# A change to a kernel

A Trainium2 kernel in raw Bass. Each change is traced through the code before it is run; then its result is given, and at the end why.

## The inputs

From the reference program:

~~~python
D_MODEL = 1024
BATCH = 1
SEQ = 256
DEPTH = 1
SSM_EXPAND = 1
D_INNER = SSM_EXPAND * D_MODEL
SSM_HEAD_DIM = 64
SSM_HEADS = D_INNER // SSM_HEAD_DIM
SSM_GROUPS = 4
D_STATE = 128
CONV_K = 4
CONV_DIM = D_INNER + 2 * SSM_GROUPS * D_STATE
SSD_CHUNK = 128
DT_MIN = 1e-3
DT_MAX = 1e-1
NSA_HEAD_DIM = 64
NSA_HEADS = D_MODEL // NSA_HEAD_DIM
NSA_GROUPS = 4
NSA_REP = NSA_HEADS // NSA_GROUPS
NSA_WIDTH = NSA_HEADS * NSA_HEAD_DIM
NSA_KV_WIDTH = NSA_GROUPS * NSA_HEAD_DIM
CMP_BLOCK = 32
CMP_STRIDE = 16
CMP_HIDDEN = 2 * NSA_HEAD_DIM
SEL_BLOCK = 64
SEL_TOPN = 8
WINDOW = 256
Q_BLOCK = 64
N_EXPERTS = 32
TOP_K = 4
D_EXPERT = D_MODEL
SWIGLU_ALPHA = 1.702
SWIGLU_LIMIT = 7.0
NORM_EPS = 1e-5
IN_WIDTHS = (
    D_INNER,
    CONV_DIM,
    SSM_HEADS,
    NSA_WIDTH,
    NSA_KV_WIDTH, NSA_KV_WIDTH,
    NSA_KV_WIDTH, NSA_KV_WIDTH,
    NSA_KV_WIDTH, NSA_KV_WIDTH,
    3 * NSA_HEADS,
    2 * D_MODEL,
)
IN_DIM = int(sum(IN_WIDTHS))
~~~

The reference program's inputs, by name, type and shape:

~~~text
x: float32 [1, 256, 1024]
mix_norm_w: float32 [1, 1024]
w_in: float32 [1, 1024, 7744]
conv_w: float32 [1, 4, 2048]
conv_b: float32 [1, 2048]
dt_bias: float32 [1, 16]
a_log: float32 [1, 16]
d_skip: float32 [1, 16]
ssm_norm_w: float32 [1, 1024]
cmp_pos_k: float32 [1, 32, 64]
cmp_w1_k: float32 [1, 2048, 128]
cmp_w2_k: float32 [1, 128, 64]
cmp_pos_v: float32 [1, 32, 64]
cmp_w1_v: float32 [1, 2048, 128]
cmp_w2_v: float32 [1, 128, 64]
w_branch_ssm: float32 [1, 1024, 1024]
w_branch_nsa: float32 [1, 1024, 1024]
w_out: float32 [1, 1024, 1024]
ffn_norm_w: float32 [1, 1024]
router_w: float32 [1, 1024, 32]
router_b: float32 [1, 32]
w_gate_up: float32 [1, 32, 1024, 2048]
b_gate_up: float32 [1, 32, 2048]
w_down: float32 [1, 32, 1024, 1024]
b_down: float32 [1, 32, 1024]
final_norm_w: float32 [1024]
~~~

## The kernel

This version passes the check below. Parts that the changes do not touch are left out, as marked.

~~~python
from contextlib import ExitStack
import concourse.bass as bass
from concourse import mybir
F32 = mybir.dt.float32
I32 = mybir.dt.int32
U32 = mybir.dt.uint32
F32R = mybir.dt.float32r
BF16 = mybir.dt.bfloat16
ALU = mybir.AluOpType
ACT = mybir.ActivationFunctionType
AX = mybir.AxisListType
P = 128
D = 1024
SEQ = 256
T = SEQ // P
KT = D // P
HEADS = 16
GROUPS = 4
# ... lines 19 to 22 left out
EXPERTS = 32
# ... lines 24 to 26 left out
CAP = 64
RING = 12
STREAM = 4
SPLITS = 3
SLOT = 2048
# ... lines 32 to 40 stand in the diff
UNITS = ([("xbc", m) for m in range(8)] + [("small", 0), ("kc", 0), ("vc", 0), ("ks", 0), ("kw", 0),
         ("w1k", 0), ("w1v", 0), ("vs", 0), ("vw", 0)] + [("q", m) for m in range(4)]
         + [("z", m) for m in range(4)] + [("mg", m) for m in range(8)]
         + [("bs", m) for m in range(4)] + [("bn", m) for m in range(4)] + [("wo", m) for m in range(4)])
NU = len(UNITS)
SPLIT_UNITS = [u for u, (kind, _) in enumerate(UNITS) if kind not in ("w1k", "w1v")]
POOL_UNITS = [u for n, u in enumerate(SPLIT_UNITS) if UNITS[u][0] in ("mg", "bs")]
def token_order():
    u = {x: n for n, x in enumerate(UNITS)}
    out = []
    def unit(kind, m=0):
# ... lines 52 to 119 left out
    first, last = out.index(("GR", 0)), out.index(("PT", 15))
# ... lines 121 to 131 left out
def hybrid_block(nc, x, mix_norm_w, w_in, conv_w, conv_b, dt_bias, a_log, d_skip, ssm_norm_w,
# ... lines 133 to 135 left out
    with ExitStack() as ctx:
        def sb(name, shape, dt=F32):
            return ctx.enter_context(nc.sbuf_tensor(name, shape, dt))
        def sem(name):
            return ctx.enter_context(nc.semaphore(name))
        def part(t, off, *dims):
            n = 1
            for d in dims:
                n *= d
            names = "abcde"[:len(dims)]
            rank = len(t.shape) - 1
            flat = t[:] if rank == 1 else t[:].rearrange(
                "p " + " ".join("wxyz"[:rank]) + " -> p (" + " ".join("wxyz"[:rank]) + ")")
            v = flat[:, off:off + n]
            if len(dims) == 1:
                return v
            return v.rearrange("p (" + " ".join(names) + ") -> p " + " ".join(names),
                               **{c: d for c, d in zip(names[1:], dims[1:])})
        def at_place(name, shape, place, dt=F32R):
            return nc.alloc_sbuf_tensor_at(name, shape, dt, offset=place)
        ring_at = -(-nc.sbuf_base // 32) * 32
        ring = sb("ring", [P, RING, SLOT])
# ... lines 158 to 163 stand in the diff
        zs_at = -(-nc.sbuf_base // 32) * 32
        ZS = sb("ZS", [P, 8, SEQ])
        xdt_at = -(-nc.sbuf_base // 32) * 32
        XDT = sb("XDT", [P, 3 * D])
# ... lines 168 to 175 left out
        qt_at = -(-nc.sbuf_base // 32) * 32
        QT = sb("QT", [P, 8, SEQ])
        kd_at = -(-nc.sbuf_base // 32) * 32
        KD = sb("KD", [P, 2, GROUPS, SEQ])
# ... lines 180 to 182 left out
        PH = sb("PH", [P, 96])
# ... lines 184 to 206 left out
        NG = sb("NG", [P, T, 48])
        ss = sb("ss", [P, 8])
# ... lines 209 to 219 stand in the diff
        YSL = at_place("YSL", [P, KT, SEQ], yv_at)
        HTHF, HTLF, OTHF, YSHF = [t[:].bitcast(F32) for t in (HTH, HTL, OTH, YSH)]
# ... lines 222 to 228 stand in the diff
        CSR = part(EC, 512, 512)
        BTK = part(ZS, 0, GROUPS, P)
# ... lines 231 to 243 left out
        PTS = part(XDT, 2048, 2, 512)
        MG = GA[:, :, 0:D]
# ... lines 246 to 253 stand in the diff
        WFC = part(PR, 32, KT)
        XTS = part(ZS, 0, KT, 2, CAP)
# ... lines 256 to 259 left out
        ATS = part(HT, 1024, 4, P)
        YSB = part(HT, 1536, 512)
# ... lines 262 to 268 stand in the diff
        CW = CWP[:, :, 0, 0:EXPERTS]
        MSK = at_place("MSK", [P, T, EXPERTS], qt_at + 4 * 1744, BF16)[:]
        MFAR = part(XDT, 768, T, EXPERTS)
# ... lines 272 to 276 left out
        RT = part(XDT, 512, 16, T, 8)
        SQX = part(XC, 2048, T, D)
        SQJ = part(XDT, 0, T, 256)
        RJ = part(ring, 0, T, D)
        IX8 = sb("IX8", [P, T, 8], U32)
# ... lines 282 to 288 stand in the diff
        proj_free = [sem(f"proj_free{i}") for i in range(3)]
        (rows_in, small_in, late_in, const_done, dve_own, act_own, pool_own, hn_ready, ht_full,
# ... lines 291 to 296 left out
         pt_act, pt_dve, pv_full, pv_read, mg_ready, mt_full, mt_ready, x2_ready, ss_ready, sq_root,
         h2_ready, h2t_full, h2t_act, h2t_dve, rt_full, lg_ready, mx_ready, te_ready, msk_ready,
# ... lines 299 to 305 stand in the diff
            "ecs_done m_done cte_done y_full y_read st_full st_ready csr_full csr_ready kcp_ready "
            "hid_act hid_full hid_t3 hid_th hid_ready hvr_ready k2_full k2_ready v2_full v2_ready "
            "gy_ready sq_ready gn_full rb_ready yn_ready cs_full cs_sub cs_exp cp_ready cp_full cp_read "
            "sc_full nm_ready ex_done w_ready p_ready pt_full pt_act pt_dve pv_full pv_read mg_ready "
            "mt_full mt_ready x2_ready ss_ready sq_root h2_ready h2t_full h2t_act h2t_dve rt_full "
            "lg_ready mx_ready te_ready msk_ready rk_full round_ready cwt_full final_in "
# ... lines 312 to 318 stand in the diff
            slot_total[u % STREAM] += 16 * loads[u]
            full_at[u] = slot_total[u % STREAM]
        bank_of, freed, uses = {}, {}, [0] * 3
        n = 0
        for u, (kind, _) in enumerate(UNITS):
# ... lines 324 to 341 left out
        at_unit = {x: n for n, x in enumerate(UNITS)}
        def taken(eng, kind, m=0):
            u = at_unit[(kind, m)]
            eng.wait_ge(proj_free[bank_of[u]], freed[u] + 1)
        def low_ready(eng, i):
            u = SPLIT_UNITS[i]
            done = [w for w in SPLIT_UNITS[:i + 1] if (w in POOL_UNITS) == (u in POOL_UNITS)]
            eng.wait_ge(wl_pool if u in POOL_UNITS else wl_ready, len(done))
        class Own:
            def __init__(self, eng, s):
                self.eng, self.s, self.n = eng, s, 0
            def mark(self, ins):
                self.n += 1
# ... lines 355 to 370 stand in the diff
            for t in range(T):
                sp.dma_start(X[:, t], x[0, P * t:P * t + P]).then_inc(x_in[t], 16)
# ... lines 373 to 376 left out
            for u, (kind, m) in enumerate(UNITS):
                if u == STREAM:
                    sp.dma_start(DTB[:], dt_bias[0].partition_broadcast(P)).then_inc(small_in, 16)
                    sp.dma_start(ALG[:], a_log[0].partition_broadcast(P)).then_inc(small_in, 16)
# ... lines 381 to 384 left out
                    sp.dma_start(W2K[:, 0], cmp_w2_k[0]).then_inc(small_in, 16)
                    sp.dma_start(W2K[:, 1], cmp_w2_k[0]).then_inc(small_in, 16)
                    sp.dma_start(W2V[:], cmp_w2_v[0]).then_inc(small_in, 16)
                    sp.dma_start(RB[:], router_b[0].partition_broadcast(P)).then_inc(small_in, 16)
                if u >= STREAM:
                    if u - STREAM in SPLIT_UNITS:
                        low_ready(sp, SPLIT_UNITS.index(u - STREAM))
                    else:
                        sp.wait_ge(unit_done, u - STREAM + 1)
                full = ring_full[u % STREAM]
                if kind == "small":
                    v = slot_view(u, KT, 64)
                    sp.dma_start(v[:, :, 0:16], w_cols(w_in, OFF_DT, 16)).then_inc(full, 16)
                    sp.dma_start(v[:, :, 16:64], w_cols(w_in, OFF_NG, 48)).then_inc(full, 16)
                elif kind in ("w1k", "w1v"):
                    w1 = cmp_w1_k if kind == "w1k" else cmp_w1_v
                    sp.dma_start(slot_view(u, 16, P), w1[0].rearrange("(k p) n -> p k n", p=P)).then_inc(full, 16)
# ... lines 402 to 405 left out
            def load_gu(e, j, slot):
                src = w_gate_up[0, e, 256 * j:256 * j + 256, :].rearrange("(p k) n -> p (k n)", k=2)
                sp.dma_start(places[slot], src).then_inc(slot_full[slot], 16)
# ... lines 409 to 459 stand in the diff
            sp.wait_ge(stored, 16 * T)
        @block.gpsimd
        def _(pool):
# ... lines 463 to 505 left out
            for kind, k in TOKENS:
# ... lines 507 to 542 left out
                elif kind == "RW":
                    b, nk = k % 3, P * (k // 8 + 1)
                    pool.wait_ge(w_ready, k + 1)
# ... lines 546 to 552 stand in the diff
            own.mark(g.tensor_copy(ONE16[:], ONE[:]))
            own.mark(g.tensor_copy(UST16, UST[:]))
# ... lines 555 to 570 stand in the diff
            for m in range(4):
                cols = slice(256 * m, 256 * m + 256)
                pool.wait_ge(x2_ready, m + 1 if m < 3 else 5)
                g.tensor_tensor(H2[:, :, cols], X[:, :, cols], WFF[:, cols].unsqueeze(1).to_broadcast([P, T, 256]),
                                ALU.mult).then_inc(h2_ready, 1)
            pool.wait_ge(unit_done, NU)
            pool.wait_ge(h2_ready, 4)
# ... lines 578 to 584 left out
        def _(pe):
# ... lines 586 to 599 left out
            def half_unit(u, half):
                kind, m = UNITS[u]
                b = bank_of[u]
                if half == 0:
                    if freed[u]:
                        pe.wait_ge(proj_free[b], freed[u])
                    if kind == "bs" and m == 0:
                        pe.wait_ge(ys_ready, 1)
# ... lines 608 to 614 stand in the diff
                wh, wl = part(WH[i % SPLITS], 0, KT, nco), part(WL[i % SPLITS], 0, KT, nco)
                if half == 0:
                    pe.wait_ge(wh_ready, i + 1)
                passes = [(wh, high), (wh, low), (wl, high)]
                if u == 0:
                    passes = [(wh, high), (wl, high), (wh, low)]
                for n, (w, src) in enumerate(passes):
                    if w is wl and half == 0:
                        low_ready(pe, i)
                    for k in range(KT):
                        if half == 0 and u == 0 and k % 2 == 0 and n != 1:
                            pe.wait_ge(ht_act if n == 0 else ht_low, k // 2 + 1)
                        if half == 0 and n < 2 and k % 2 == 0 and u == at_unit[("wo", 0)]:
                            pe.wait_ge((mt_ready, mt_low)[n], k // 2 + 1)
# ... lines 629 to 634 left out
                if half == 1:
                    ins.then_inc(unit_done, 1)
                elif u == at_unit[("wo", 3)]:
                    ins.then_inc(wo_half, 1)
# ... lines 639 to 643 left out
            for kind, k in TOKENS:
# ... lines 645 to 807 left out
                elif kind == "PV":
# ... lines 809 to 821 left out
                    for y in range(2):
                        for bl in range(t + 1):
                            for hh in range(2):
                                last = y == 1 and bl == t
# ... lines 826 to 863 left out
            def bias(s):
                for c in range(4):
                    mm(psum[64 * (c % 2):64 * (c % 2) + 64, c // 2, :], OHE[0:96, s],
                       BG3[0:96, 512 * c:512 * c + 512], start=True, stop=False)
# ... lines 868 to 875 left out
            def gather(n):
                pe.wait_ge(spr_ready, n)
                for k in range(KT):
                    for t in range(T):
                        first = 256 * (k // 2) + k % 2
                        ins = mm(bank(5 + k // 4, P, off=P * (k % 4)), H2[:, t, first:first + 255:2],
                                 SPR[:, t].rearrange("p a b -> p (a b)"), start=(t == 0), stop=(t == T - 1))
                    if k % 4 == 3:
                        ins.then_inc(xte_full, 1)
            def gate_up(s, j, slot, loads_n):
                pe.wait_ge(slot_full[slot], loads_n)
                w = places[slot]
                for k in (2 * j, 2 * j + 1):
                    for c in range(4):
                        at = 2048 * (k % 2) + 512 * c
                        ins = mm(psum[64 * (c % 2):64 * (c % 2) + 64, c // 2, :], XTS[:, k, s],
                                 w[:, at:at + 512], start=False, stop=(k == KT - 1))
                ins.then_inc(unit_done, 1)
            def down(j, slot, loads_n):
                pe.wait_ge(slot_full[slot], loads_n)
                w = places[slot]
                for hf in range(2):
                    for k in range(2):
                        lhs = ATS[:, 2 * j + k, 64 * hf:64 * hf + 64]
                        for h in range(2):
                            at = 2048 * hf + 1024 * k + 512 * h
                            ins = mm(psum[64 * h:64 * h + 64, 2, :], lhs, w[:, at:at + 512],
                                     start=(j + hf + k == 0), stop=(j == 1 and hf + k == 2))
                ins.then_inc(unit_done, 1)
            def act_turned(n):
                pe.wait_ge(act_ready, n)
                for jb in range(4):
                    first = 256 * (jb // 2) + jb % 2
                    ins = tr(bank(7, 4, P)[:, jb], ABU[:, first:first + 255:2])
                ins.then_inc(at_full, 1)
            def weights_turned():
# ... lines 912 to 914 left out
                ins.then_inc(ct_full, 1)
            def combine(n, s):
                pe.wait_ge(y_ready, n + 1)
                pe.wait_ge(o_read, n * 2 + 1)
                for t in range(T):
                    for h in range(2):
                        r = slice(64 * h, 64 * h + 64)
                        ins = mm(psum[:, 3 + 2 * t + h, :], CTS[r, s, t], YSB[r, :], start=True, stop=True)
                    ins.then_inc(o_full, 1)
            pe.wait_ge(h2_ready, 4)
            gather(1)
            for j in range(GU_U):
                pe.wait_ge(xte_ready, 1 if j < 2 else 2)
                gate_up(0, j, FIRST_SLOT[j], 16)
                if j == 1:
                    pe.wait_ge(cw_ready, 1)
                    for t in range(T):
# ... lines 932 to 977 stand in the diff
            a = nc.scalar.activation
            rows = [(mix_norm_w, 8), (ssm_norm_w, 8), (conv_b, 16), (conv_w, 64), (cmp_pos_k, 16),
                    (cmp_pos_v, 16)]
            at = 0
            for w, nrow in rows:
                flat = w[0] if len(w.shape) == 2 else w[0].rearrange("a b -> (a b)")
                act.dma_start(PR[at:at + nrow, :], flat.rearrange("(a b) -> a b", b=P)).then_inc(rows_in, 16)
# ... lines 985 to 988 left out
            a(part(YV, 0, D), X[:, 0], ACT.Square, accum_out=ss[:, 0:1]).then_inc(ss_ready, 1)
            act.wait_ge(dve_own, 2)
            a(ss[:, 2:4], ss[:, 0:2], ACT.Sqrt).then_inc(sq_root, 1)
            def split(u):
                i = SPLIT_UNITS.index(u)
                act.wait_ge(ring_full[u % STREAM], full_at[u])
                if i >= SPLITS:
                    act.wait_ge(unit_done, SPLIT_UNITS[i - SPLITS] + 1)
                n = KT * (64 if UNITS[u][0] == "small" else 256)
                a(WH[i % SPLITS][:, 0:n], slot_view(u, n), ACT.Copy).then_inc(wh_ready, 1)
# ... lines 999 to 1008 left out
            for kind, k in TOKENS:
                if kind == "W":
                    split(k)
                elif kind == "LD":
                    act.wait_ge(pv_read, 16)
# ... lines 1014 to 1024 stand in the diff
                elif kind == "P":
                    what, m = UNITS[k]
                    if what == "wo":
# ... lines 1028 to 1043 left out
                    act.wait_ge(unit_done, k + 1)
                    if what == "xbc":
                        for f in range(2):
                            ch = 2 * m + f
                            ins = a(XC[:, ch], pv[:, f], ACT.Identity, scale=PH[:, 16 + 48 + ch:16 + 49 + ch],
                                    bias=PH[:, ch:ch + 1])
# ... lines 1050 to 1123 left out
                elif kind == "GR":
                    act.wait_ge(gn_full, 4)
                    for b in range(2):
                        a(CTE[:, b], psum[:, 6 + b], ACT.Ln, scale=0.25 / 256, bias=ss[:, 6:7]).then_inc(gn_read, 1)
# ... lines 1128 to 1140 left out
                elif kind == "SC":
                    b, nk = k % 3, P * (k // 8 + 1)
                    act.wait_ge(nm_ready, k + 1)
                    for hh in range(2):
                        for y in range(2):
                            q = 2 * hh + y
                            ins = a(SP[b][:, hh, y, 0:nk], SP[b][:, hh, y, 0:nk], ACT.Exp,
                                    bias=AMX[:, b, 1, q:q + 1], accum_out=AMX[:, b, 2, q:q + 1])
# ... lines 1149 to 1155 left out
                elif kind == "PV":
                    t, j = k // 8, k % 8
                    act.wait_ge(pv_full, k + 1)
                    a(OTH[:, j, P * t:P * t + P], bank(7, P), ACT.Copy).then_inc(ot_high, 1)
                elif kind == "MT":
                    act.wait_ge(mt_full, k + 1)
                    a(HTH[:, 2 * k:2 * k + 2].rearrange("p a b -> p (a b)"), psum[:, 3 + k % 2], ACT.Copy,
                      scale=0.5).then_inc(mt_ready, 1)
            act.wait_ge(unit_done, NU)
# ... lines 1165 to 1170 stand in the diff
            act.wait_ge(mx_ready, 1)
            for t in range(T):
                ins = a(RT[:, 2, t, 0:TOPK], MX8[:, t, 0:TOPK], ACT.Exp, bias=RT[:, 1, t, 0:1],
                        accum_out=RT[:, 3, t, 0:1])
            ins.then_inc(te_ready, 1)
            def tokens_in(fulls):
                for b in range(2):
                    act.wait_ge(xte_full, fulls + (b - 1))
                    a(XTS[:, 4 * b:4 * b + 4].rearrange("p a b c -> p (a b c)"), psum[:, 5 + b], ACT.Copy
                      ).then_inc(xte_ready, 1)
            def sigmoid(n):
                act.wait_ge(g_ready, n)
                a(SGA, GBU, ACT.Sigmoid, scale=1.702).then_inc(sig_ready, 1)
            def act_in(n):
                act.wait_ge(at_full, n)
                a(ATS.rearrange("p a b -> p (a b)"), psum[:, 7], ACT.Copy).then_inc(at_ready, 1)
            def down_out(units):
                act.wait_ge(unit_done, units)
                a(YSB, psum[:, 2], ACT.Copy).then_inc(y_ready, 1)
            def weights_in(n):
                act.wait_ge(ct_full, n)
                a(CTS.rearrange("p a b c -> p (a b c)"), psum[:, 7], ACT.Copy).then_inc(ct_ready, 1)
# ... lines 1193 to 1196 left out
            act.wait_ge(zero_ready, 1)
            act.wait_ge(bd_in, 16 * 2)
# ... lines 1199 to 1219 stand in the diff
                a(SQX[:, t], X[:, t], ACT.Square, accum_out=ss[:, t:t + 1]).then_inc(ss_ready, 1)
            act.wait_ge(lg_ready, 3)
            a(ss[:, 2:4], ss[:, 0:2], ACT.Sqrt).then_inc(sq_root, 1)
        @block.vector
        def _(dve):
# ... lines 1225 to 1244 left out
            def split(u):
                i = SPLIT_UNITS.index(u)
                dve.wait_ge(wh_ready, i + 1)
                n = KT * (64 if UNITS[u][0] == "small" else 256)
                v.tensor_tensor(WL[i % SPLITS][:, 0:n], slot_view(u, n), WHF[i % SPLITS][:, 0:n], ALU.subtract
                                ).then_inc(wl_ready, 1)
# ... lines 1251 to 1254 left out
            v.tensor_tensor(WL[0][:], slot_view(0, SLOT), WHF[0], ALU.subtract).then_inc(wl_ready, 1)
            for b in range(4):
# ... lines 1257 to 1262 left out
                ins.then_inc(ht_low, 1)
            split(1)
            n_th = 0
            for kind, k in TOKENS:
# ... lines 1267 to 1269 left out
                elif kind == "YS":
                    dve.wait_ge(ys_high, 1)
                    v.tensor_tensor(YSL[:], YV[:], YSHF, ALU.subtract).then_inc(ys_ready, 1)
                elif kind == "PV":
                    t, j = k // 8, k % 8
                    dve.wait_ge(ot_high, k + 1)
                    v.tensor_tensor(OTL[:, j, P * t:P * t + P], bank(7, P), OTHF[:, j, P * t:P * t + P],
# ... lines 1277 to 1283 stand in the diff
                elif kind == "P":
                    what, m = UNITS[k]
# ... lines 1286 to 1289 left out
                    dve.wait_ge(unit_done, k + 1)
                    if what == "xbc":
                        dve.wait_ge(hv_done, m + 1)
                        for tap in (2, 1, 0):
                            back = 3 - tap
# ... lines 1295 to 1539 left out
            for t in range(T):
                if t == 0:
                    dve.wait_ge(wo_half, 1)
                else:
                    dve.wait_ge(unit_done, NU)
                xo = X[:, t, 768:D]
                v.tensor_tensor(xo, xo, bank(bank_of[NU - 1], T, 256)[:, t], ALU.add).then_inc(x2_ready, 1)
# ... lines 1547 to 1550 left out
            own.mark(v.tensor_reduce(ss[:, 0:2], RT[:, 9, :, 0:4], AX.X, ALU.add))
            own.settle()
            v.tensor_scalar(ss[:, 0:2], ss[:, 0:2], 1.0 / D, EPS, ALU.mult, ALU.add).then_inc(lg_ready, 1)
# ... lines 1554 to 1560 stand in the diff
                                                in1=RB[:], op0=ALU.mult, op1=ALU.add))
            own.settle()
# ... lines 1563 to 1580 left out
            v.tensor_scalar(RT[:, 1, :, 0:1], MX8[:, :, 0:1], -1.0, None, ALU.mult).then_inc(mx_ready, 1)
# ... lines 1582 to 1593 left out
            own.mark(v.tensor_reduce(RT[:, 6, 0, 0:1], bank(4, EXPERTS), AX.X, ALU.max))
            own.settle()
            own.mark(v.tensor_scalar(RT[:, 7, 0, 0:3], TH3[:], RT[:, 6, 0, 0:1], None, ALU.is_lt))
# ... lines 1597 to 1603 stand in the diff
                own.mark(v.reciprocal(RT[:, 4, t, 0:1], RT[:, 3, t, 0:1]))
            own.settle()
# ... lines 1606 to 1619 left out
            def prepare(e0, base, first=False):
                cols = bass.ds(e0, 2)
                if first:
                    dve.sem_inc(dve_own, 5)
                v.tensor_copy(C2[:, 0], SLT[:, :, cols]).then_inc(dve_own, 1)
                v.tensor_copy(C2[:, 1], CW[:, :, cols]).then_inc(dve_own, 1)
                if not first:
                    v.tensor_copy(OHE[0:96], IDB[0:96, cols].unsqueeze(2).to_broadcast([96, 2, CAP])
                                  ).then_inc(dve_own, 1)
                dve.wait_ge(dve_own, base + (7 if first else 3))
                if not first:
                    for t in range(T):
                        for s in range(2):
                            v.tensor_scalar(SPR[:, t, s], IOT[:, 0:CAP], C2[:, 0, t, s:s + 1], ss[:, 4 + t:5 + t],
                                            ALU.is_equal, ALU.mult).then_inc(dve_own, 1)
                    dve.wait_ge(dve_own, base + 7)
                    dve.sem_inc(spr_ready, 1)
                v.tensor_scalar(SLT[:, :, cols], SLT[:, :, cols], float(-CAP), None, ALU.add).then_inc(dve_own, 1)
                for t in range(T):
                    for s in range(2):
                        v.tensor_scalar(CPR[:, t, s], IOT[:], C2[:, 0, t, s:s + 1], C2[:, 1, t, s:s + 1],
                                        ALU.is_equal, ALU.mult).then_inc(dve_own, 1)
                dve.wait_ge(dve_own, base + 12)
                dve.sem_inc(prep_done, 1)
            def gated(n, units, own_at):
                dve.wait_ge(unit_done, units)
                gu = psum[:, 0:2, :].rearrange("p q (f two) -> p q f two", two=2)
                v.tensor_scalar(GBU.rearrange("p (q f) -> p q f", q=2), gu[:, :, :, 0], 7.0, None, ALU.min
                                ).then_inc(g_ready, 1)
                v.tensor_scalar(LBU.rearrange("p (q f) -> p q f", q=2), gu[:, :, :, 1], 7.0, -7.0,
                                ALU.min, ALU.max).then_inc(gu_read, 1)
                dve.wait_ge(sig_ready, n)
                v.tensor_tensor(GBU, GBU, SGA, ALU.mult).then_inc(dve_own, 1)
                dve.wait_ge(dve_own, own_at)
                dve.wait_ge(gu_read, n)
                v.scalar_tensor_tensor(out=ABU, in0=LBU, scalar=1.0, in1=GBU, op0=ALU.add, op1=ALU.mult
                                       ).then_inc(act_ready, 1)
            def summed(n):
                for t in range(T):
                    dve.wait_ge(o_full, n * 2 + (t + 1))
                    xo = X[:, t].rearrange("p (a b) -> p a b", a=2)
                    v.tensor_tensor(xo, xo, psum[:, 3 + 2 * t:5 + 2 * t, :], ALU.add).then_inc(o_read, 1)
            PREP = 12
            prepare(0, own.n, first=True)
            base = own.n + PREP + 1
# ... lines 1665 to 1682 stand in the diff
            dve.wait_ge(ss_ready, 4)
            v.tensor_scalar(ss[:, 0:2], ss[:, 0:2], 1.0 / D, EPS, ALU.mult, ALU.add).then_inc(lg_ready, 2)
# ... lines 1685 to 1690 stand in the diff
_INS = ['x', 'mix_norm_w', 'w_in', 'conv_w', 'conv_b', 'dt_bias', 'a_log', 'd_skip', 'ssm_norm_w',
        'cmp_pos_k', 'cmp_w1_k', 'cmp_w2_k', 'cmp_pos_v', 'cmp_w1_v', 'cmp_w2_v', 'w_branch_ssm',
        'w_branch_nsa', 'w_out', 'ffn_norm_w', 'router_w', 'router_b', 'w_gate_up', 'b_gate_up', 'w_down',
# ... lines 1694 to 1709 left out
~~~

## The check

Each version is built for the chip and then run in the instruction-level simulator with its race detector on. The run must end, and the outputs must be finite and agree with the reference within bounds. A version can fail by a data race, a semaphore race, a deadlock, NaN or inf, wrong values, a read of memory that it has not written, or a refusal by the build. The simulator fills memory that was never written with NaN and refuses most reads of bytes that still belong to an earlier tile.

## Change 1, to the kernel above

~~~diff
--- before.py
+++ after.py
@@ -32,9 +32,11 @@
 BIG = 2 * SLOT
 SLOTS = 8
 GU_U, DN_U = 4, 2
-PERIOD = 2 * (GU_U + DN_U)
-FIRST_SLOT = (0, 1, 2, 3)
-LOOP_SLOT = (4, 5, 6, 7, 0, 1, 2, 3, 4, 5, 6, 7)
+PAIR = 2 * (GU_U + DN_U)
+PERIOD = 2 * PAIR
+ONCE = SLOTS
+FIRST_SLOT = (0, 1, 2, ONCE)
+LOOP_SLOT = tuple((n + 3) % SLOTS for n in range(PERIOD))
 OFF_Z, OFF_XBC, OFF_DT, OFF_Q = 0, 1024, 3072, 3088
 OFF_KC, OFF_VC, OFF_KS, OFF_VS, OFF_KW, OFF_VW = 4112, 4368, 4624, 4880, 5136, 5392
 OFF_NG, OFF_MG = 5648, 5696
@@ -158,6 +160,7 @@
         X = sb("X", [P, T, D])
         ht_at = -(-nc.sbuf_base // 32) * 32
         HT = sb("HT", [P, KT, SEQ])
+        xc_at = -(-nc.sbuf_base // 32) * 32
         XC = sb("XC", [P, 16, SEQ])
         yv_at = -(-nc.sbuf_base // 32) * 32
         YV = sb("YV", [P, 8, SEQ])
@@ -209,11 +212,13 @@
         HID = sb("HID", [P, 2, GROUPS, 16])
         BDK = sb("BDK", [P, GROUPS, 2, 16])
         AMX = sb("AMX", [P, 3, 4, 4])
+        OHE = sb("OHE", [P, 2, CAP], BF16)
         slot_at = [ring_at + 4 * SLOT * i for i in range(RING)]
         HTL = at_place("HTL", [P, KT, SEQ], slot_at[STREAM])
         OTL = at_place("OTL", [P, KT, SEQ], slot_at[STREAM + 1])
-        WH = [at_place(f"WH{i}", [P, SLOT], slot_at[STREAM + 2 + i]) for i in range(SPLITS)]
-        WL = [at_place(f"WL{i}", [P, SLOT], slot_at[STREAM + 2 + SPLITS + i]) for i in range(SPLITS)]
+        WH = [at_place(f"WH{i}", [P, SLOT], slot_at[STREAM + 2 + 2 * i]) for i in range(SPLITS)]
+        WL = [at_place(f"WL{i}", [P, SLOT], slot_at[STREAM + 3 + 2 * i]) for i in range(SPLITS)]
+        MTL = at_place("MTL", [P, KT, SEQ], qt_at)
         HTH = at_place("HTH", [P, KT, SEQ], ht_at)
         OTH = at_place("OTH", [P, KT, SEQ], zs_at)
         YSH = at_place("YSH", [P, KT, SEQ], ec_at)
@@ -222,7 +227,8 @@
         WHF = [t[:].bitcast(F32) for t in WH]
         places = [at_place("slot0", [P, BIG], xdt_at + 4 * D, F32)[:],
                   at_place("slot1", [P, BIG], ec_at, F32)[:]]
-        places += [part(ring, i * SLOT, BIG) for i in (2, 0, 4, 6, 8, 10)]
+        places += [part(ring, i * SLOT, BIG) for i in (4, 2, 8, 0, 10, 6)]
+        places += [at_place("once", [P, BIG], xc_at + 4 * 2048, F32)[:]]
         VBD = part(ST, 0, 2, 8, DH)
         PCS = part(E, 0, T, HEADS, 16)
         PCT = part(E, 512, T, 2, P)
@@ -246,8 +252,8 @@
         H2 = part(XC, 0, T, D)
         H2T = part(XC, 2048, KT, SEQ)
         WFF = part(YV, 0, D)
-        WFN = part(YV, 1024, D)
-        BGF = part(QT, 0, 2048)
+        WFN = part(KD, 1024, D)
+        BGF = [part(KD, 1024, D), part(YV, 1024, D)]
         BG3 = at_place("BG3", [P, 2048], kd_at, BF16)[:]
         UST16 = at_place("UST16", [P, P], pr_at + 4 * 64, BF16)[:]
         IDB = part(PR, 0, EXPERTS)
@@ -262,7 +268,6 @@
         CTS = part(QT, 0, 2, T, P)
         SPR = part(QT, 512, T, 2, CAP)
         CPR = part(QT, 768, T, 2, P)
-        OHE = at_place("OHE", [P, 2, CAP], qt_at + 4 * 1280, BF16)[:]
         C2 = part(QT, 1408, 2, T, 2)
         SLT = part(QT, 1424, T, EXPERTS)
         CWP = part(QT, 1488, T, 2, CAP)
@@ -282,7 +287,7 @@
         RCI = sb("RCI", [P, 1], I32)
         psum = ctx.enter_context(nc.psum_tensor("psum", [P, 8, 512], F32))
         ring_full = [sem(f"ring_full{i}") for i in range(STREAM)]
-        slot_full = [sem(f"slot_full{i}") for i in range(SLOTS)]
+        slot_full = [sem(f"slot_full{i}") for i in range(SLOTS + 1)]
         unit_done = sem("unit_done")
         x_in = [sem(f"x_in{t}") for t in range(T)]
         wl_pool = sem("wl_pool")
@@ -299,7 +304,7 @@
          rk_full, round_ready, cwt_full, final_in, norm_ready, stored, prep_done, xte_full,
          xte_ready, gu_read, ct_full, ct_ready, y_ready, o_full, o_read, g_ready, sig_ready, act_ready,
          at_full, at_ready, zero_ready, cw_ready, gn_read, sq2_ready, bd_in, spr_ready, wh_ready,
-         wl_ready, ys_high, ys_ready, ht_low, mt_low, ot_high, bg_in, bias_ready, rw_ready, wo_half) = [sem(n) for n in (
+         wl_ready, ys_high, ys_ready, ht_low, mt_low, ot_high, bg_in, bias_ready, rw_ready, wo_half, wfn_in, bg_in2) = [sem(n) for n in (
             "rows_in small_in late_in const_done dve_own act_own pool_own hn_ready ht_full ht_act "
             "par_full par_ready hv_done th_ready th_used xd_done dt_e dt_w dt_l adt_ready s1_full "
             "cs_ready de_ready xt_full xdt_ready bt_ready xde_ready a_full csb_read gm_ready e_exp "
@@ -312,7 +317,7 @@
             "norm_ready stored prep_done xte_full xte_ready gu_read ct_full ct_ready y_ready o_full "
             "o_read g_ready sig_ready act_ready at_full at_ready zero_ready cw_ready gn_read sq2_ready "
             "bd_in spr_ready wh_ready wl_ready ys_high ys_ready ht_low mt_low ot_high bg_in bias_ready "
-            "rw_ready wo_half").split()]
+            "rw_ready wo_half wfn_in bg_in2").split()]
         loads = {u: 2 if UNITS[u][0] == "small" else 1 for u in range(NU)}
         full_at, slot_total = {}, [0] * STREAM
         for u in range(NU):
@@ -355,16 +360,16 @@
                 ins.then_inc(self.s, 1)
             def settle(self):
                 self.eng.wait_ge(self.s, self.n)
-        EX2 = EXPERTS // 2
-        def units_to(i, n):
-            return i * PERIOD + (NU + GU_U + n)
+        EX4 = EXPERTS // 4
+        def units_to(pair, n):
+            return pair * PAIR + (NU + GU_U + n)
         def loop_loads(i, pos):
             slot = LOOP_SLOT[pos]
             before = LOOP_SLOT[:pos].count(slot) + FIRST_SLOT.count(slot)
             return i * (16 * LOOP_SLOT.count(slot)) + 16 * (before + 1)
         def rounds(eng):
             eng.wait_ge(round_ready, 1)
-            return eng.value_load(RCI[0:1, 0:1], min_val=EX2 - 1, max_val=4 * EX2 - 1)
+            return eng.value_load(RCI[0:1, 0:1], min_val=EX4 - 1, max_val=4 * EX4 - 1)
         block = ctx.enter_context(nc.Block())
         @block.sync
         def _(sp):
@@ -409,51 +414,55 @@
             def load_dn(e, j, slot):
                 src = w_down[0, e, 512 * j:512 * j + 512, :].rearrange("(u p k) n -> p u (k n)", u=2, k=2)
                 sp.dma_start(places[slot].rearrange("p (u n) -> p u n", u=2), src).then_inc(slot_full[slot], 16)
-            def load_at(pos, odd, even, nxt):
-                slot = LOOP_SLOT[pos]
-                if pos < 4:
-                    load_gu(odd, pos, slot)
-                elif pos < 6:
-                    load_dn(even, pos - 4, slot)
-                elif pos < 10:
-                    load_gu(nxt, pos - 6, slot)
+            def load_at(pos, e, nxt, slot):
+                h, n = pos // PAIR, pos % PAIR
+                if n < 4:
+                    load_gu(e + (2 * h + 1), n, slot)
+                elif n < 6:
+                    load_dn(e + 2 * h, n - 4, slot)
+                elif n < 10:
+                    load_gu(nxt if h else e + 2, n - 6, slot)
                 else:
-                    load_dn(odd, pos - 10, slot)
+                    load_dn(e + (2 * h + 1), n - 10, slot)
+            def first_load(n):
+                if n < GU_U:
+                    load_gu(0, n, FIRST_SLOT[n])
+                else:
+                    load_at(n - GU_U, 0, 4, LOOP_SLOT[n - GU_U])
             sp.wait_ge(pv_read, 16)
-            load_gu(0, 0, 0)
+            first_load(0)
             sp.wait_ge(unit_done, at_unit[("bs", 3)] + 1)
-            load_gu(0, 1, 1)
+            first_load(1)
+            sp.wait_ge(unit_done, at_unit[("bn", 3)] + 1)
+            first_load(2)
             low_ready(sp, len(SPLIT_UNITS) - 3)
             low_ready(sp, len(SPLIT_UNITS) - 2)
-            load_gu(0, 2, 2)
+            first_load(4)
+            sp.wait_ge(unit_done, at_unit[("wo", 1)] + 1)
+            first_load(5)
             low_ready(sp, len(SPLIT_UNITS) - 4)
             low_ready(sp, len(SPLIT_UNITS) - 1)
-            load_gu(0, 3, 3)
+            first_load(6)
+            sp.wait_ge(unit_done, at_unit[("wo", 2)] + 1)
+            first_load(7)
             sp.wait_ge(unit_done, NU)
-            for pos in range(GU_U):
-                load_at(pos, 1, 0, 2)
-            for pos in range(GU_U, PERIOD):
-                slot = LOOP_SLOT[pos]
-                if slot in FIRST_SLOT:
-                    sp.wait_ge(unit_done, NU + FIRST_SLOT.index(slot) + 1)
-                else:
-                    sp.wait_ge(unit_done, NU + GU_U + LOOP_SLOT.index(slot) + 1)
-                load_at(pos, 1, 0, 2)
+            first_load(8)
+            sp.wait_ge(bias_ready, 1)
+            sp.wait_ge(rt_full, 1)
+            sp.wait_ge(h2_ready, 4)
+            first_load(3)
+            for n in range(9, GU_U + PERIOD):
+                before = max(q for q in range(n) if (FIRST_SLOT + LOOP_SLOT)[q] == (FIRST_SLOT + LOOP_SLOT)[n])
+                sp.wait_ge(unit_done, NU + before + 1)
+                first_load(n)
             last = rounds(sp)
             with sp.Fori(1, last) as i:
                 for pos in range(PERIOD):
-                    slot = LOOP_SLOT[pos]
-                    earlier = [q for q in range(pos) if LOOP_SLOT[q] == slot]
-                    back = earlier[-1] if earlier else max(q for q in range(PERIOD) if LOOP_SLOT[q] == slot) - PERIOD
-                    sp.wait_ge(unit_done, units_to(i, back + 1))
-                    e = (i % EX2) * 2
-                    load_at(pos, e + 1, e, ((i + 1) % EX2) * 2)
-            for pos in (0, 1, 2, 3, 4, 5, 10, 11):
-                slot = LOOP_SLOT[pos]
-                earlier = [q for q in range(min(pos, 6)) if LOOP_SLOT[q] == slot]
-                back = earlier[-1] if earlier else max(q for q in range(PERIOD) if LOOP_SLOT[q] == slot) - PERIOD
-                sp.wait_ge(unit_done, units_to(last, back + 1))
-                load_at(pos, EXPERTS - 1, EXPERTS - 2, 0)
+                    sp.wait_ge(unit_done, units_to(i * 2, pos - SLOTS + 1))
+                    load_at(pos, (i % EX4) * 4, ((i + 1) % EX4) * 4, LOOP_SLOT[pos])
+            for n, pos in enumerate((*range(PAIR + 6), PERIOD - 2, PERIOD - 1)):
+                sp.wait_ge(unit_done, units_to(last * 2, n - SLOTS + 1))
+                load_at(pos, EXPERTS - 4, 0, LOOP_SLOT[n])
             for t in range(T):
                 sp.wait_ge(norm_ready, t + 1)
                 sp.dma_start(out[0, P * t:P * t + P], RJ[:, t]).then_inc(stored, 16)
@@ -546,7 +555,7 @@
                     v = SP[b][:, :, :, 0:nk]
                     g.tensor_tensor(v, v, AMX[:, b, 3].rearrange("p (h y) -> p h y", h=2).unsqueeze(3)
                                     .to_broadcast([P, 2, 2, nk]), ALU.mult).then_inc(p_ready, 1)
-            pool.wait_ge(late_in, 16 * 4)
+            pool.wait_ge(late_in, 16 * 3)
             g.tensor_tensor(RW_, RW_, WFC.unsqueeze(2).to_broadcast([P, KT, EXPERTS]), ALU.mult).then_inc(rw_ready, 1)
             pool.wait_ge(par_full, 1)
             pool.wait_ge(ht_full, 1)
@@ -555,16 +564,19 @@
             own.mark(g.tensor_tensor(IDB[0:96], IDN[0:96, 0:32], IDN[0:96, 32:64], ALU.add))
             own.settle()
             own.mark(g.tensor_tensor(IDB[0:96], IDB[0:96], IDN[0:96, 64:96], ALU.add))
-            pool.wait_ge(bg_in, 16 * 3)
-            own.mark(g.tensor_copy(BG3[0:96], BGF[0:96]))
-            own.settle()
-            own.mark(g.tensor_tensor(BGF[0:96], BGF[0:96], BG3[0:96], ALU.subtract))
-            own.settle()
-            own.mark(g.tensor_copy(BG3[32:64], BGF[32:64]))
-            own.mark(g.tensor_copy(BG3[64:96], BGF[64:96]))
-            own.settle()
-            own.mark(g.tensor_tensor(BG3[64:96], BGF[64:96], BG3[64:96], ALU.subtract))
-            own.settle()
+            for c in range(2):
+                pool.wait_ge((bg_in, bg_in2)[c], 16 * 3)
+                wide, terms = BGF[c], BG3[:, D * c:D * c + D]
+                own.mark(g.tensor_copy(terms[0:96], wide[0:96]))
+                own.settle()
+                own.mark(g.tensor_tensor(wide[0:96], wide[0:96], terms[0:96], ALU.subtract))
+                own.settle()
+                own.mark(g.tensor_copy(terms[32:64], wide[32:64]))
+                own.settle()
+                own.mark(g.tensor_copy(terms[64:96], wide[64:96]))
+                own.settle()
+                own.mark(g.tensor_tensor(terms[64:96], wide[64:96], terms[64:96], ALU.subtract))
+                own.settle()
             own.mark(g.tensor_copy(OHE[0:96], IDB[0:96, 0:2].unsqueeze(2).to_broadcast([96, 2, CAP])))
             own.settle()
             pool.sem_inc(bias_ready, 1)
@@ -608,7 +620,7 @@
                     if kind == "bn" and m == 0:
                         pe.wait_ge(pv_read, 16)
                 feature_major = kind in ("xbc", "kc", "vc", "ks", "kw", "q", "z")
-                high, low = {"bs": (YSH, YSL), "bn": (OTH, OTL)}.get(kind, (HTH, HTL))
+                high, low = {"bs": (YSH, YSL), "bn": (OTH, OTL), "wo": (HTH, MTL)}.get(kind, (HTH, HTL))
                 rows = slice(P * half, P * half + P)
                 nco = 64 if kind == "small" else 256
                 i = SPLIT_UNITS.index(u)
@@ -932,46 +944,56 @@
                         ins = tr(bank(4, T, P)[:, t], CWP[:, t].rearrange("p a b -> p (a b)"))
                     ins.then_inc(cwt_full, 1)
             last = rounds(pe)
-            def odd_half(i, final):
-                pe.wait_ge(gu_read, i * 2 + 1)
+            def odd_half(pair, i, pos, final):
+                def at(n):
+                    return LOOP_SLOT[pos + n], loop_loads(i, pos + n)
+                pe.wait_ge(gu_read, pair * 2 + 1)
                 bias(1)
-                gate_up(1, 0, LOOP_SLOT[0], loop_loads(i, 0))
-                combine(i * 2, 1)
-                pe.wait_ge(prep_done, i + 1)
+                gate_up(1, 0, *at(0))
+                combine(pair * 2, 1)
+                pe.wait_ge(prep_done, pair + 1)
                 weights_turned()
-                gate_up(1, 1, LOOP_SLOT[1], loop_loads(i, 1))
-                gate_up(1, 2, LOOP_SLOT[2], loop_loads(i, 2))
-                pe.wait_ge(ct_ready, i + 1)
-                act_turned(i * 2 + 1)
-                gate_up(1, 3, LOOP_SLOT[3], loop_loads(i, 3))
+                gate_up(1, 1, *at(1))
+                gate_up(1, 2, *at(2))
+                pe.wait_ge(ct_ready, pair + 1)
+                act_turned(pair * 2 + 1)
+                gate_up(1, 3, *at(3))
                 if not final:
-                    pe.wait_ge(o_read, i * 4 + 3)
-                    gather(i + 2)
-                pe.wait_ge(at_ready, i * 2 + 1)
+                    pe.wait_ge(o_read, pair * 4 + 3)
+                    gather(pair + 2)
+                pe.wait_ge(at_ready, pair * 2 + 1)
                 for j in range(DN_U):
-                    down(j, LOOP_SLOT[4 + j], loop_loads(i, 4 + j))
+                    down(j, *at(4 + j))
+            def even_half(pair, i, pos):
+                def at(n):
+                    return LOOP_SLOT[pos + n], loop_loads(i, pos + n)
+                pe.wait_ge(gu_read, pair * 2 + 2)
+                pe.wait_ge(prep_done, pair + 2)
+                bias(0)
+                pe.wait_ge(xte_ready, pair * 2 + 4)
+                gate_up(0, 0, *at(6))
+                combine(pair * 2 + 1, 0)
+                gate_up(0, 1, *at(7))
+                gate_up(0, 2, *at(8))
+                act_turned(pair * 2 + 2)
+                gate_up(0, 3, *at(9))
+                pe.wait_ge(at_ready, pair * 2 + 2)
+                for j in range(DN_U):
+                    down(j, *at(10 + j))
             with pe.Fori(0, last) as i:
-                odd_half(i, False)
-                pe.wait_ge(gu_read, i * 2 + 2)
-                pe.wait_ge(prep_done, i + 2)
-                bias(0)
-                pe.wait_ge(xte_ready, i * 2 + 4)
-                gate_up(0, 0, LOOP_SLOT[6], loop_loads(i, 6))
-                combine(i * 2 + 1, 0)
-                gate_up(0, 1, LOOP_SLOT[7], loop_loads(i, 7))
-                gate_up(0, 2, LOOP_SLOT[8], loop_loads(i, 8))
-                act_turned(i * 2 + 2)
-                gate_up(0, 3, LOOP_SLOT[9], loop_loads(i, 9))
-                pe.wait_ge(at_ready, i * 2 + 2)
-                for j in range(DN_U):
-                    down(j, LOOP_SLOT[10 + j], loop_loads(i, 10 + j))
-            odd_half(last, True)
-            combine(last * 2 + 1, 0)
-            act_turned(last * 2 + 2)
-            pe.wait_ge(at_ready, last * 2 + 2)
+                odd_half(i * 2, i, 0, False)
+                even_half(i * 2, i, 0)
+                odd_half(i * 2 + 1, i, PAIR, False)
+                even_half(i * 2 + 1, i, PAIR)
+            odd_half(last * 2, last, 0, False)
+            even_half(last * 2, last, 0)
+            odd_half(last * 2 + 1, last, PAIR, True)
+            combine(last * 4 + 3, 0)
+            act_turned(last * 4 + 4)
+            pe.wait_ge(at_ready, last * 4 + 4)
             for j in range(DN_U):
-                down(j, LOOP_SLOT[10 + j], loop_loads(last, 10 + j))
-            combine(last * 2 + 2, 1)
+                down(j, LOOP_SLOT[PAIR + 6 + j], loop_loads(last, PAIR + 6 + j))
+            combine(last * 4 + 4, 1)
         @block.scalar
         def _(act):
             own = Own(act, act_own)
@@ -1014,11 +1036,11 @@
                     act.wait_ge(unit_done, at_unit[("bs", 3)] + 1)
                     act.dma_start(RW_, router_w[0].rearrange("(k p) e -> p k e", p=P)).then_inc(late_in, 16)
                     act.dma_start(WFF, ffn_norm_w[0].partition_broadcast(P)).then_inc(late_in, 16)
-                    act.dma_start(WFN, final_norm_w.partition_broadcast(P)).then_inc(late_in, 16)
                     act.dma_start(WFC, ffn_norm_w[0].rearrange("(k p) -> p k", p=P),
                                   allow_slow_non_contiguous=True).then_inc(late_in, 16)
-                    for r in (0, 32, 64):
-                        act.dma_start(BGF[r:r + EXPERTS, :], b_gate_up[0]).then_inc(bg_in, 16)
+                    for c in range(2):
+                        for r in (0, 32, 64):
+                            act.dma_start(BGF[c][r:r + EXPERTS, :], b_gate_up[0][:, D * c:D * c + D]).then_inc((bg_in, bg_in2)[c], 16)
                 elif kind == "YS":
                     act.wait_ge(yn_ready, 1)
                     a(YSH[:], YV[:], ACT.Copy).then_inc(ys_high, 1)
@@ -1165,6 +1187,8 @@
             for h in range(2):
                 act.dma_start(YSB[64 * h:64 * h + EXPERTS], b_down[0][:, 512 * h:512 * h + 512]
                               ).then_inc(bd_in, 16)
+            act.wait_ge(bias_ready, 1)
+            act.dma_start(WFN, final_norm_w.partition_broadcast(P)).then_inc(wfn_in, 16)
             act.wait_ge(lg_ready, 1)
             a(ss[:, 2:4], ss[:, 0:2], ACT.Sqrt).then_inc(sq_root, 1)
             a(junk[:, 0:1], ss[:, 6:7], ACT.Exp)
@@ -1199,21 +1223,25 @@
             act.sem_inc(y_ready, 1)
             sigmoid(1)
             last = rounds(act)
+            def pair_out(pair):
+                weights_in(pair + 1)
+                act_in(pair * 2 + 1)
+                sigmoid(pair * 2 + 2)
+                tokens_in(pair * 2 + 4)
+                down_out(units_to(pair, 6))
+                act_in(pair * 2 + 2)
+                sigmoid(pair * 2 + 3)
+                down_out(units_to(pair, 12))
             with act.Fori(0, last) as i:
-                weights_in(i + 1)
-                act_in(i * 2 + 1)
-                sigmoid(i * 2 + 2)
-                tokens_in(i * 2 + 4)
-                down_out(units_to(i, 6))
-                act_in(i * 2 + 2)
-                sigmoid(i * 2 + 3)
-                down_out(units_to(i, 12))
-            weights_in(last + 1)
-            act_in(last * 2 + 1)
-            sigmoid(last * 2 + 2)
-            down_out(units_to(last, 6))
-            act_in(last * 2 + 2)
-            down_out(units_to(last, 8))
+                pair_out(i * 2)
+                pair_out(i * 2 + 1)
+            pair_out(last * 2)
+            weights_in(last * 2 + 2)
+            act_in(last * 4 + 3)
+            sigmoid(last * 4 + 4)
+            down_out(units_to(last * 2 + 1, 6))
+            act_in(last * 4 + 4)
+            down_out(units_to(last * 2 + 1, 8))
             a(junk[:, 0:1], ss[:, 6:7], ACT.Sqrt)
             for t in range(T):
                 act.wait_ge(final_in, t + 1)
@@ -1277,7 +1305,7 @@
                                     ALU.subtract).then_inc(pv_read, 1)
                 elif kind == "MT":
                     dve.wait_ge(mt_ready, k + 1)
-                    v.scalar_tensor_tensor(out=HTL[:, 2 * k:2 * k + 2].rearrange("p a b -> p (a b)"),
+                    v.scalar_tensor_tensor(out=MTL[:, 2 * k:2 * k + 2].rearrange("p a b -> p (a b)"),
                                            in0=psum[:, 3 + k % 2], scalar=0.5,
                                            in1=HTHF[:, 2 * k:2 * k + 2].rearrange("p a b -> p (a b)"),
                                            op0=ALU.mult, op1=ALU.subtract).then_inc(mt_low, 1)
@@ -1554,7 +1582,6 @@
             dve.wait_ge(sq_root, 2)
             own.mark(v.reciprocal(ss[:, 4:6], ss[:, 2:4]))
             own.settle()
-            dve.wait_ge(bias_ready, 1)
             dve.wait_ge(rt_full, 1)
             for t in range(T):
                 own.mark(v.scalar_tensor_tensor(out=LG[:, t], in0=bank(5 + t, EXPERTS), scalar=ss[:, 4 + t:5 + t],
@@ -1597,7 +1624,7 @@
             own.settle()
             own.mark(v.tensor_reduce(RT[:, 8, 0, 0:1], RT[:, 7, 0, 0:3], AX.X, ALU.add))
             own.settle()
-            v.tensor_scalar(RCI[:], RT[:, 8, 0, 0:1], float(EX2), float(EX2 - 1), ALU.mult, ALU.add).then_inc(round_ready, 1)
+            v.tensor_scalar(RCI[:], RT[:, 8, 0, 0:1], float(EX4), float(EX4 - 1), ALU.mult, ALU.add).then_inc(round_ready, 1)
             dve.sem_inc(o_read, 1)
             dve.wait_ge(te_ready, 1)
             for t in range(T):
@@ -1665,18 +1692,22 @@
             per = PREP + 2
             gated(1, NU + GU_U, base)
             last = rounds(dve)
+            def pair_summed(pair, nxt):
+                summed(pair * 2)
+                dve.wait_ge(ct_full, pair + 1)
+                prepare(nxt, pair * per + base)
+                gated(pair * 2 + 2, units_to(pair, 4), pair * per + (base + PREP + 1))
+                summed(pair * 2 + 1)
+                gated(pair * 2 + 3, units_to(pair, 10), pair * per + (base + PREP + 2))
             with dve.Fori(0, last) as i:
-                summed(i * 2)
-                dve.wait_ge(ct_full, i + 1)
-                prepare(((i + 1) % EX2) * 2, i * per + base)
-                gated(i * 2 + 2, units_to(i, 4), i * per + (base + PREP + 1))
-                summed(i * 2 + 1)
-                gated(i * 2 + 3, units_to(i, 10), i * per + (base + PREP + 2))
-            summed(last * 2)
-            gated(last * 2 + 2, units_to(last, 4), last * per + (base + 1))
-            summed(last * 2 + 1)
-            for t in range(T):
-                dve.wait_ge(o_full, last * 4 + (t + 5))
+                pair_summed(i * 2, (i % EX4) * 4 + 2)
+                pair_summed(i * 2 + 1, ((i + 1) % EX4) * 4)
+            pair_summed(last * 2, EXPERTS - 2)
+            summed(last * 4 + 2)
+            gated(last * 4 + 4, units_to(last * 2 + 1, 4), last * (2 * per) + (per + base + 1))
+            summed(last * 4 + 3)
+            for t in range(T):
+                dve.wait_ge(o_full, last * 8 + (t + 9))
                 xo = X[:, t].rearrange("p (a b) -> p a b", a=2)
                 v.tensor_tensor(xo, xo, psum[:, 3 + 2 * t:5 + 2 * t, :], ALU.add).then_inc(final_in, 1)
             dve.wait_ge(final_in, T)
@@ -1685,6 +1716,7 @@
             dve.wait_ge(sq_root, 3)
             v.reciprocal(ss[:, 4:6], ss[:, 2:4]).then_inc(lg_ready, 1)
             dve.wait_ge(lg_ready, 4)
+            dve.wait_ge(wfn_in, 16)
             for t in range(T):
                 v.scalar_tensor_tensor(out=RJ[:, t], in0=X[:, t], scalar=ss[:, 4 + t:5 + t], in1=WFN,
                                        op0=ALU.mult, op1=ALU.mult).then_inc(norm_ready, 1)
~~~

### Trace

1. Hunks, in order.
- Constants: PAIR=12, PERIOD=24, ONCE=8, FIRST_SLOT (0,1,2,8), LOOP_SLOT=(n+3)%8.
- `xc_at` recorded; OHE becomes its own tensor (256 B per partition); WH/WL interleaved in ring slots 6..11; MTL placed over QT.
- `places` reordered; a ninth place "once" at XC float 2048.
- WFN to KD 1024, BGF split over KD 1024 and YV 1024; old OHE place dropped.
- A ninth `slot_full`; semaphores `wfn_in` and `bg_in2`.
- EX4 and `units_to(pair, n)`; the round count in units of four experts.
- SP: first loads, loop and tail rewritten.
- Pool: `late_in` 48 instead of 64; bias split done per half.
- PE: `wo` reads MTL; the loop body becomes two pairs.
- ACT: LD loads, WFN load, `pair_out`. DVE: MTL write, `bias_ready` wait removed, `pair_summed`, `wfn_in` wait.

2. Place sizes. BIG is 4096 floats. "once" spans XC floats 2048..4095 plus the next 2048 floats. XC holds 16*256=4096 floats and YV 2048, so it ends exactly at YV's end. It aliases H2T, SQX, WFF and BGF[1]. BG3 is 2048 bf16, or 4096 B, which is KD floats 0..1023; BGF[0] and WFN take 1024..2047. MTL is 2048 floats, exactly QT.

3. Are the first places free when loaded? UNITS gives 8+9+4+4+8+4+4+4=45, so NU=45; the wo units are 41..44 and split indices 39..42, using WH/WL 0,1,2,0 and stream slots 1,2,3,0.
- Load 2, place 2 = ring 4,5 (HTL, OTL): it waits for bn 3 done. HTL's last reader is mg, earlier in UNITS, because wo now reads `(HTH, MTL)`. Free.
- Load 4, place 3 = ring 2,3: waits for the lows of indices 40 and 41, which are wo1 and wo2 on stream slots 2 and 3. The low follows `wh_ready`, so both readers of the ring are past.
- Load 5, place 4 = ring 8,9 (WH1, WL1): last user index 40 = wo1, and `("wo", 1)` done is waited for.
- Load 6, place 5 = ring 0,1: lows of 39 and 42, that is wo0 and wo3.
- Load 7, place 6 = ring 10,11 (WH2, WL2): wo2 done. Load 8, place 7 = ring 6,7: NU.
Each alias has its matching wait.

4. Load 3 into "once". WFF is read by Pool up to `h2_ready` 4; BGF[1] is read up to `bias_ready`; H2T is read by the router product, signalled by `rt_full`. All three are waited for before `first_load(3)`. Can SP block for ever here? Those signals come from Pool and PE work that uses no expert load, and loads 4 to 8 are already issued. ACT's SQX write comes at the end, after unit 3 is long done. Ordered.

5. Loads 9..27. Sequence n=9 is pos 5, slot 0, earlier q=0, wait NU+1. n=11: slot 2, q=2, wait NU+3. n=12: pos 8, slot 3, q=4, wait NU+5. n=27: pos 23, slot 2, q=19, wait NU+20. PE takes the four first units and then positions 0..23 in order, so unit n ends at NU+n+1. Correct.

6. Loop trips. Position p of trip i is unit NU+4+24i+p; the slot's earlier use is eight units before. `units_to(i * 2, pos - SLOTS + 1)` is 24i+NU+4+p-7, precisely that unit's completion. For i=1, p=0 it is NU+21, the end of position 16 of trip 0, slot (19)%8=3, the same slot as position 0.
`slot_full`: slot 3 at position 0 expects 16, position 8 expects 32, position 16 expects 48; trip 1 adds 48. Slot 0 at position 5 expects 32, after its first 16. Slot 8 expects 16 once. All agree with the DMAs, and a slot's next DMA is issued only after its former one was consumed, so no two in flight share a count.

7. Experts. With e=0: positions 0..3 gate-up 1, 4..5 down 0, 6..9 gate-up 2, 10..11 down 1, 12..15 gate-up 3, 16..17 down 2, 18..21 gate-up 4, 22..23 down 3. This is PE's order: odd then even half, twice. For trip 7 the next is ((8)%8)*4=0. The maximum index is 28+3=31, within bounds.
RCI is 8r+7, r in 0..3, so `last` is 7..31 and last%8=7. The tail's `EXPERTS - 4` fits.

8. Tail. The list is positions 0..17, then 22, 23 at n=18,19 with LOOP_SLOT[18]=5 and [19]=6. PE's last `down` uses `LOOP_SLOT[PAIR + 6 + j]`, which is 18+j, with `loop_loads(last, 18+j)`. They agree. The skipped gate-up units also make waits `n - 7` right.

9. PE, ACT and DVE counts with final pair L=2*last+1. PE: combine 2L+1 = 4*last+3, turned 2L+2 = 4*last+4, final combine 4*last+4. ACT: weights L+1 = 2*last+2, act 4*last+3, sigmoid 4*last+4, down units_to(L,6) and units_to(L,8); the skipped four units make 8 right. DVE: summed 2L = 4*last+2, own count L*per+base+1 = last*(2*per)+per+base+1, o_full 4L+t+5 = 8*last+t+9. All agree. `prepare` takes experts 4i+2, then 4(i+1), then 30. Gathers pair+2 meet tokens 2*pair+4 each pair, including pair 2*last.

10. MTL. DVE writes after `mt_ready`, behind PE's `mt_full`; PE issues those after the attention products read QT. PE waits `mt_low` at wo0 in pass 1, `(wh, low)`. Later QT tenants that are visible start after `unit_done` NU: Pool waits for it, and DVE waits for it at t=1 of the x2 add. The dtype is F32R, as HTL's was. WAR and RAW both closed.

11. LD and Pool. RW_, WFF and WFC give 48 on `late_in`, equal to the new wait. Each half of BGF gets three DMAs on its own semaphore, waited at 48. KD is free, since ACT waits `pv_read` 16 first; YV 1024 was WFN's place under the same waits. The residual steps per half are the old ones on half the columns: 32:64 and 64:96 take rounded remainders, 64:96 then the third term. Each is settled by `own`, and GpSimd touches SBUF only. WFN's DMA waits `bias_ready`, after the last BGF[0] access, and DVE waits `wfn_in` before reading. Any unseen waiter for 64 on `late_in` would starve; none is printed.

12. The removed `dve.wait_ge(bias_ready, 1)`. What did it guard? BGF in QT against DVE's writes there; that alias is gone. It also ordered IDB for DVE's `prepare` and OHE, ONE16, UST16 for PE through DVE. From unit 3, PE waits `slot_full[8]`, whose DMA follows `bias_ready`, so DVE's later IDB read and OHE overwrite, behind `unit_done`, are ordered. PE's own first `bias(0)` and the rank product need a wait of PE's in lines 868 to 875 or nearby, which are left out; `bias_ready` as a signal is most natural there. No printed line shows a fault, yet this remains the weakest link.

13. Space. OHE adds 256 B per partition; the total cannot be formed. Its partitions and dtype are unchanged.

14. Weighing. No printed line yields a fault; slot arithmetic, counts and aliases agree on first, middle and last trips. The riskiest new access is the DMA into "once" over H2T, WFF and BGF[1], closed by the waits on `rt_full`, `h2_ready` and `bias_ready`. The residual risk is a race on BG3, OHE or UST16 if PE lacks its own wait. The forecast is a pass.

Verdict before the run: it passes the check (chance of passing: 82 in 100).

### Result

The version passed the check.

## Why change 1 passed

A near version failed with a semaphore race:

~~~text
SemaphoreRace: Pool (I-706) waits for semaphore $240 bg_in >= 48, which can be met by Activation (I-4997) (incremented it to 16), Activation (I-4998) (incremented it to 32), Activation (I-4999) (incremented it to 48) and also by Activation (I-5000) (incremented it to 64), Activation (I-5001) (incremented it to 80), Activation (I-5002) (incremented it to 96): on hardware the wait may pass after either.
~~~

From that version to this one:

~~~diff
--- before.py
+++ after.py
@@ -305,5 +305,5 @@
          xte_ready, gu_read, ct_full, ct_ready, y_ready, o_full, o_read, g_ready, sig_ready, act_ready,
          at_full, at_ready, zero_ready, cw_ready, gn_read, sq2_ready, bd_in, spr_ready, wh_ready,
-         wl_ready, ys_high, ys_ready, ht_low, mt_low, ot_high, bg_in, bias_ready, rw_ready, wo_half, wfn_in) = [sem(n) for n in (
+         wl_ready, ys_high, ys_ready, ht_low, mt_low, ot_high, bg_in, bias_ready, rw_ready, wo_half, wfn_in, bg_in2) = [sem(n) for n in (
             "rows_in small_in late_in const_done dve_own act_own pool_own hn_ready ht_full ht_act "
             "par_full par_ready hv_done th_ready th_used xd_done dt_e dt_w dt_l adt_ready s1_full "
@@ -318,5 +318,5 @@
             "o_read g_ready sig_ready act_ready at_full at_ready zero_ready cw_ready gn_read sq2_ready "
             "bd_in spr_ready wh_ready wl_ready ys_high ys_ready ht_low mt_low ot_high bg_in bias_ready "
-            "rw_ready wo_half wfn_in").split()]
+            "rw_ready wo_half wfn_in bg_in2").split()]
         loads = {u: 2 if UNITS[u][0] == "small" else 1 for u in range(NU)}
         full_at, slot_total = {}, [0] * STREAM
@@ -566,5 +566,5 @@
             own.mark(g.tensor_tensor(IDB[0:96], IDB[0:96], IDN[0:96, 64:96], ALU.add))
             for c in range(2):
-                pool.wait_ge(bg_in, 16 * 3 * (c + 1))
+                pool.wait_ge((bg_in, bg_in2)[c], 16 * 3)
                 wide, terms = BGF[c], BG3[:, D * c:D * c + D]
                 own.mark(g.tensor_copy(terms[0:96], wide[0:96]))
@@ -1041,5 +1041,5 @@
                     for c in range(2):
                         for r in (0, 32, 64):
-                            act.dma_start(BGF[c][r:r + EXPERTS, :], b_gate_up[0][:, D * c:D * c + D]).then_inc(bg_in, 16)
+                            act.dma_start(BGF[c][r:r + EXPERTS, :], b_gate_up[0][:, D * c:D * c + D]).then_inc((bg_in, bg_in2)[c], 16)
                 elif kind == "YS":
                     act.wait_ge(yn_ready, 1)
~~~

The easiest place to break was the split bias load. `BGF` is now two buffers, filled by six DMAs from the Activation queue. Pool starts on half 0 while the second half's DMAs may still be in flight.

The passing version keeps `pool.wait_ge((bg_in, bg_in2)[c], 16 * 3)` paired with `.then_inc((bg_in, bg_in2)[c], 16)`. Each semaphore gets exactly three increments of 16, so 48 needs all three DMAs of that half.

The near version put all six on `bg_in` and waited for `16 * 3 * (c + 1)`. Its message names that first wait: `bg_in >= 48` can be met by I-4997, I-4998 and I-4999, and also by I-5000, I-5001 and I-5002.

The rule comes from the message. The Trainium skill's DMA page agrees: up to 16 engines finish independently, so a later DMA's increments can fill an earlier DMA's count. Pool could then copy rows of `BGF[0]` that have not landed; stale bias on a chip is possible, not run.

The slot order is kept by `units_to(i * 2, pos - SLOTS + 1)`, and the "once" place by the waits on `bias_ready`, `rt_full` and `h2_ready`.

The trace in hindsight. The forecast was right. Step 11 decided it: "three DMAs on its own semaphore, waited at 48" is the very pairing whose absence failed the near version. Step 6 applies the same check to the slots, with no two DMAs in flight sharing a count.

Step 12 misses a printed order. ACT's new `act.wait_ge(bias_ready, 1)` stands before the `Sqrt` that raises `sq_root` to 2, and DVE still has `dve.wait_ge(sq_root, 2)`. DVE therefore stays behind `bias_ready` without the removed wait, and so does PE work that waits for DVE's later signals; only PE work issued before those, such as the first `bias(0)`, rests on left-out lines.

Steps 4, 10 and 12 lean partly on left-out lines: the router product, the attention reads of `QT`, and a PE wait for `bias_ready`. The pass settles step 11's doubt about an unseen waiter for 64 on `late_in`, and, for the simulator, step 12's doubt about `BG3`, `OHE` and `UST16`. Step 13's open space total is settled for the build.

To carry over. When one load is split into parts that are consumed separately, check that each part's DMAs increment a semaphore of their own, or that the later part's increments are ordered after the earlier part's wait or after the increments it counts, because otherwise a partial count on a shared one can be filled by the later part's DMAs.
